# A change to a kernel

A Trainium2 kernel in raw Bass. Each change is traced through the code before it is run; then its result is given, and at the end why.

## The inputs

From the reference program:

~~~python
D_MODEL = 1024
BATCH = 1
SEQ = 512
DEPTH = 1
N_META = 16
HEAD_DIM = 64
SWA_Q_HEADS = D_MODEL // (2 * HEAD_DIM)
SWA_KV_HEADS = max(SWA_Q_HEADS // 4, 1)
SWA_GROUP = SWA_Q_HEADS // SWA_KV_HEADS
FOX_HEADS = D_MODEL // (2 * HEAD_DIM)
SWA_Q_W = SWA_Q_HEADS * HEAD_DIM
SWA_KV_W = SWA_KV_HEADS * HEAD_DIM
FOX_W = FOX_HEADS * HEAD_DIM
D_MIX = SWA_Q_W + FOX_W
OFF_QA = SWA_Q_W
OFF_KA = OFF_QA + SWA_KV_W
OFF_VA = OFF_KA + SWA_KV_W
OFF_QB = OFF_VA + FOX_W
OFF_KB = OFF_QB + FOX_W
OFF_VB = OFF_KB + FOX_W
D_PROJ = OFF_VB + FOX_HEADS
WINDOW = 128
BLOCK = 128
N_BUCKETS = 32
MAX_DISTANCE = 128
D_FF = -(-8 * D_MODEL // (3 * 256)) * 256
EPS = 1e-6
NEG_INF = -1e30
DEPTH_2 = 2
CONF_WIDTH = 512
CONF_KERNEL = 31
SC_WIDTH = 512
SC_KERNEL = 3
MLA_HEADS = 8
QK_NOPE = 64
QK_ROPE = 32
V_HEAD = 64
Q_LORA = 384
KV_LORA = 256
MLA_WIDTH = MLA_HEADS * V_HEAD
ROPE_THETA = 10000.0
Q_BLOCK = 128
N_BRANCH = 3
LN_EPS = 1e-5
RMS_EPS = 1e-6
ADA_SCALE = 0.5
def setup_inputs(seed=0):
    out = dict(first_inputs(seed))
    for name, value in second_inputs(seed + 1).items():
        if name != "x":
            out[name + "_2"] = value
    return out
def setup_inputs(seed=0):
    import zlib
    import numpy as np
    out = dict(_drawn_inputs(seed))
    spreads = {}
    factors = {'sinks': 8.0,
     'b_ada_2': 4.742,
     'conv_a_w_2': 3.335,
     'conv_a_b_2': 8.0,
     'ln_a_g_2': 8.0,
     'ln_a_b_2': 8.0,
     'w_a_out_2': 3.112,
     'q_norm_g_2': 8.0,
     'kv_norm_g_2': 8.0,
     'w_uq_2': 8.0,
     'w_ukv_2': 5.327,
     'w_c_out_2': 5.282}
    for name, (base, spread) in spreads.items():
        noise = np.random.default_rng([zlib.crc32(name.encode()), seed]).standard_normal(out[name].shape)
        drawn = base * np.exp(spread * noise) if base else spread * noise
        out[name] = __import__('jax').numpy.asarray(drawn.astype(out[name].dtype))
    for name, factor in factors.items():
        out[name] = (out[name] * factor).astype(out[name].dtype)
    return out
~~~

## The kernel

This version passes the check below. Parts that the changes do not touch are left out, as marked.

~~~python
import math
from contextlib import ExitStack
import numpy as np
import concourse.bass as bass
from concourse import mybir
ALU = mybir.AluOpType
ACT = mybir.ActivationFunctionType
AX = mybir.AxisListType
F32 = mybir.dt.float32
F32R = mybir.dt.float32r
I32 = mybir.dt.int32
P = 128
T = 512
NM = 16
D = 1024
KD = D // P
DH = 64
HEADS = 8
FF = 2816
KF = FF // P
NB = T // P
LAYERS = 2
CA, TAPS, CB = 512, 31, 3
KC = CA // P
BIG = 1e30
DEEPNORM_ALPHA = (2 * LAYERS) ** 0.25
MLA_SCALE = (64 + 32) ** -0.5
TWO_PI_1 = 6.28125
TWO_PI_2 = float(np.float32(int((2 * math.pi - TWO_PI_1) * 2 ** 20) / 2 ** 20))
TWO_PI_3 = 2 * math.pi - TWO_PI_1 - TWO_PI_2
ROUND = 1.5 * 2 ** 23
SLOT = 2048
NBUF = 3
S_IN, S_OUT, S_GU, S_DOWN = 0, 9, 13, 35
SLOTS1 = 46
L_BANK1 = 3 + 2 + 4 + 4 + 6
L_LAT, L_CG, L_UQ, L_UKV, L_A, L_B, L_M, L_WO = 0, 3, 5, 7, 8, 14, 22, 40
SLOTS2 = 44
N_SLOTS = SLOTS1 + LAYERS * SLOTS2
ROW_W, ROW_M = 384, 272
ROW = ROW_W + ROW_M
V_BADA, V_CAW = 0, 24
V_CAB = V_CAW + KC * TAPS
V_LAG, V_LAB = V_CAB + KC, V_CAB + 2 * KC
V_CBW = V_LAB + KC
V_QG = V_CBW + KC * CB
V_KG = V_QG + 3
V_LG, V_LB = V_KG + 2, V_KG + 2 + KD
NV2 = V_LB + KD
def tri(b):
    return b * (b + 1) // 2
class Tally:
    def __init__(self, base=0):
        self.base, self.n = base, 0
    def add(self, k=1):
        self.n += k
    def val(self, extra=0):
        return self.base + (self.n + extra)
class Fills:
    def __init__(self, base0=0, base1=0):
        self.f = [Tally(base0), Tally(base1)]
    def take(self, b):
        self.f[b].add()
        return self.f[b].val()
class Chain:
    def __init__(self, eng, sem, base=0):
        self.eng, self.sem, self.base, self.n = eng, sem, base, 0
    def mark(self, ins):
        ins.then_inc(self.sem, 1)
        self.n += 1
        return self.n
    def need(self, mark):
        self.eng.wait_ge(self.sem, self.base + mark)
    def link(self, ins):
        self.need(self.mark(ins))
TF1, TF2 = 3 + NB + 1 + 3 + 6 + 6 + KF + KD - 1, 68
FILL1 = (5 + 3 + 4 + 4 + KF + 1, 4 + 3 + 4 + 4 + KF + 1)
FILL2 = 56
EARLY = KD // 2
SQ1, SQ2 = 4 * KD, 5 + 2 * KC + EARLY + KD
SPREADS1 = 4
SQUARES2 = 5 + KC + KD + 2
# ... lines 83 to 88 stand in the diff
S_Q2, S_QA, S_OF, S_OW = 6, 7, 9, 11
Q2_TILES, QA_TILES, OF_TILES = 2, 4, 8
DENSE_STEPS = KD * (Q2_TILES + QA_TILES) + 4 * OF_TILES
FIRST_STEPS = 7
def dense_until(j):
    return FIRST_STEPS + -(-(j + 1) * (DENSE_STEPS - FIRST_STEPS) // BATCHES)
def dense_step(i):
    n1 = KD * (Q2_TILES + QA_TILES)
    if i < n1:
        t = i // KD
        return t, i % KD, KD, S_Q2 + t // 2, t % 2
    t = (i - n1) // 4
    return Q2_TILES + QA_TILES + t, (i - n1) % 4, 4, S_OF + t // 4, t % 4
def tiles_ended(j):
    return [dense_step(i)[0] for i in range(dense_until(j - 1), dense_until(j))
            if dense_step(i)[1] == dense_step(i)[2] - 1]
SPLITS = {j0 + k: (g, k) for j0, g in ((2, 8), (9, 9), (15, 10), (22, 11), (27, 12)) for k in range(4)}
def batch_head(j):
    return 2 * (j // 4) + j % 2
def batch_blocks(j):
    first = j // 2 % 2 == 0
    if j < FOX_BATCHES:
        return (0, 3) if first else (1, 2)
    return (0, 1) if first else (2, 3)
def batch_keys(j, b):
    return NM + P * (b + 1 if j < FOX_BATCHES else min(b, 1) + 1)
def batch_columns(j):
    first, second = batch_blocks(j)
    n1, n2 = batch_keys(j, first), batch_keys(j, second)
    c2 = T - NM if j < FOX_BATCHES and second == 3 else T
    return ((first, n1, 0, 0), (second, n2, c2, n1))
def batch_turned(j):
    first, second = batch_blocks(j)
    if j >= FOX_BATCHES:
        return ((0, 0), (1, 0), (1, 1)) if second == 1 else ((2, 1), (2, 2), (3, 2), (3, 3))
    if second == 3:
        return ((0, 0), (3, 0), (3, 1), (3, 2), (3, 3))
    return ((1, 0), (2, 0), (1, 1), (2, 1), (2, 2))
def program(nc, a, out):
    ctx = ExitStack()
    with ctx:
        base = (nc.sbuf_base + 31) // 32 * 32
        at = [base]
        def sb_at(name, shape, dt, offset):
            assert offset + 4 * int(np.prod(shape[1:])) <= nc.sbuf_usable_end // 32 * 32, name
            return nc.alloc_sbuf_tensor_at(name, shape, dt, offset=offset)
        def sb(name, shape, dt=F32, offset=None):
            if offset is not None:
                at[0] = offset
            t = sb_at(name, shape, dt, at[0])
            at[0] += (4 * int(np.prod(shape[1:])) + 31) // 32 * 32
            return t
        def sem(name):
            return ctx.enter_context(nc.semaphore(name))
        h = sb("h", [P, KD, T])
        o_xh = at[0]
        Xh1 = sb("Xh1", [P, KD, NM + T], F32R)
        Xh = sb_at("Xh", [P, KD, T], F32R, o_xh)
        o_xl = at[0]
        Xl1 = sb("Xl1", [P, KD, NM + T], F32R)
        Xf1 = sb_at("Xf1", [P, KD, NM + T], F32, o_xl)
        Xl = sb_at("Xl", [P, KD, T], F32R, o_xl)
        Xf = sb_at("Xf", [P, KD, T], F32, o_xl)
        o_wlo = at[0]
        w_raw = sb("w_raw", [P, NBUF, SLOT])
        w_lo = sb_at("w_lo", [P, NBUF, SLOT], F32R, o_wlo)
        o_whi = at[0]
        w_hi = sb("w_hi", [P, NBUF, SLOT], F32R)
        ident = sb("ident", [P, P])
        ones = sb("ones", [P, P])
        mask = sb("mask", [P, NM + 384 + P])
        vec1 = sb("vec1", [P, 4 * KD])
        vec2 = sb("vec2", [P, LAYERS, NV2])
        ropec = sb("ropec", [P, 4])
        ada = sb("ada", [P, LAYERS * 24])
        eps = sb("eps", [P, 2])
        pos = sb_at("pos", [P, T], I32, at[0])
        rope_q = sb("rope_q", [P, T])
        o_sq = at[0]
        sq = sb("sq", [P, 2, T])
        acc = sb("acc", [P, T])
        R = sb("R", [P, T])
# ... lines 171 to 257 left out
        sig = sq[:, 0, :]
# ... lines 259 to 282 left out
        ps = ctx.enter_context(nc.psum_tensor("ps", [P, 8 * T], F32))
        def bank(b, n=T, p0=0, p1=P, c0=0):
# ... lines 285 to 302 left out
        bank_read = [sem("bank_read0"), sem("bank_read1")]
        sq_ready = sem("sq_ready")
        sq_added = sem("sq_added")
        sum_full = sem("sum_full")
        diag_done = sem("diag_done")
        r_spread = sem("r_spread")
        mean_added = sem("mean_added")
        mean_full = sem("mean_full")
# ... lines 311 to 316 left out
        rt_done = sem("rt_done")
# ... lines 318 to 387 left out
        h_scaled = sem("h_scaled")
# ... lines 389 to 408 left out
        def _(pool):
# ... lines 410 to 422 left out
            def add_up(n, norm, tiles):
                if not (isinstance(norm, int) and norm == 0):
                    pool.wait_ge(consts_in, 16 * N_CONST)
                    pool.wait_ge(sum_full, norm)
# ... lines 427 to 429 left out
                nc.gpsimd.tensor_tensor(acc[:, :], first, second, ALU.add).then_inc(sq_added, 2)
                for j, (src, ready, count) in enumerate(tiles[2:]):
                    pool.wait_ge(ready, count)
                    pool.wait_ge(sq_added, n + (j + 2))
                    nc.gpsimd.tensor_tensor(acc[:, :], acc[:, :], src, ALU.add).then_inc(sq_added, 1)
            def squares(k0, n, ready):
                return [(sq[:, (k0 + j) % 2, :], sq_ready, ready + (j + 1)) for j in range(n)]
# ... lines 437 to 463 left out
            for L in range(LAYERS):
                n, norm = SQ1 + SQ2 * L, NORM1 + NORM2 * L
                nsq = SQ1 + SQUARES2 * L
# ... lines 467 to 470 left out
                pool.wait_ge(sq_added, n + 5)
# ... lines 472 to 477 left out
                add_up(n + (5 + 2 * KC), norm + 4,
                       [(h[:, j, :], bank_read[j % 2], FILL1[j % 2] + FILL2 * L + (FILL2 - 5 + j // 2 + 1))
                        for j in range(EARLY)])
                add_up(n + (5 + 2 * KC + EARLY), norm + 5, squares(0, KD - 2, nsq + (5 + KC)))
                pool.wait_ge(sum_full, norm + 7)
                pool.sem_inc(sq_added, 2)
        @block.tensor
        def _(pe):
# ... lines 486 to 514 left out
            def sums(norm, n_added):
                pe.wait_ge(sq_added, n_added)
                if not (isinstance(norm, int) and norm == 0):
                    pe.wait_ge(rt_done, norm)
                nc.tensor.matmul(bank(B_ST), ones[:, :], acc[:, :], start=True, stop=True).then_inc(sum_full, 1)
            def token_sums(norm, n_added, late, b):
                pe.wait_ge(sq_added, n_added)
                if norm:
                    pe.wait_ge(rt_done, norm)
                for t in range(NB):
                    last = nc.tensor.matmul(bank(b, 1, c0=t), acc[:, t * P:(t + 1) * P], ones[:, 0:1], start=t == 0,
                                            stop=not late and t == NB - 1)
                for i in late:
                    pe.wait_ge(sq_ready, KD * norm + i + 1)
                    for t in range(NB):
                        last = nc.tensor.matmul(bank(b, 1, c0=t), sq[:, i % 2, t * P:(t + 1) * P], ones[:, 0:1],
                                                start=False, stop=i == KD - 1 and t == NB - 1)
                last.then_inc(sum_full, 1)
# ... lines 533 to 781 left out
                    whi, wlo = w(S_OW + 1, k * T + j * P)
                    last = mm3(bank(j), whi, wlo, oh[4 + k], ol[4 + k], k == 0, k == 3)
                last.then_inc(slot_done if j == 3 else tile_full, 1)
            def two_slots(g, ready, b0, norm=None):
                split_ready(g)
                for k in range(KD):
                    pe.wait_ge(lo_done, ready + k + 1)
                    if norm is not None and k == KD - 1:
                        token_sums(norm, (norm + 1) * KD, (), B_ST)
                    for i in range(4):
                        if i == 2:
                            split_ready(g + 1, k // 2)
                        if norm is not None and k == KD - 1 and i == 3:
                            spread(norm + 1, B_O)
                        whi, wlo = w(g + i // 2, k * 2 * P + i % 2 * P)
                        last = mm3(bank(b0 + i), whi, wlo, Xh[:, k, :], Xl[:, k, :], k == 0, k == KD - 1)
                        if k == KD - 1:
                            last.then_inc(tile_full if i % 2 == 0 else slot_done, 1)
            keep_busy(2, bank(B_O), T)
            token_sums(1, 2 * KD - 1, (KD - 1,), B_ST)
            keep_busy(1, bank(B_O), T)
            spread(2, 5)
            keep_busy(3, bank(B_O), T)
            for b in range(2):
                wait_fill(fills, b)
            two_slots(S_GU, KD, 0, norm=2)
            for b in range(2):
                fills.f[b].add(1)
            for g in range(S_GU + 2, S_DOWN):
                split_ready(g)
                for j in range(2):
                    pe.wait_ge(bank_read[j], fills.f[j].val(-1))
                    fills.take(j)
                    for k in range(KD):
                        whi, wlo = w(g, k * 2 * P + j * P)
                        last = mm3(bank(2 * ((g - S_GU) % 2) + j), whi, wlo, Xh[:, k, :], Xl[:, k, :],
                                   k == 0, k == KD - 1)
                    last.then_inc(tile_full if j == 0 else slot_done, 1)
            def down_bank(j):
                if j in (0, 2):
                    pe.wait_ge(bank_read[0], fills.f[0].val())
                if j == 1:
                    pe.wait_ge(bank_read[1], fills.f[1].val(-1))
                if j in (6, 3):
                    pe.wait_ge(bank_read[1], fills.f[1].val())
            def down_slot(q):
                g = S_DOWN + q
                split_ready(g)
                def product(kk, j):
                    r = 2 * (q % 2) + kk
                    whi, wlo = w(g, kk * D + j * P)
                    return mm3(bank(j), whi, wlo, act_h[:, r, :], act_l[:, r, :],
                               q == 0 and kk == 0, q == KF // 2 - 1 and kk == 1)
                if q < KF // 2 - 1:
                    for kk in range(2):
                        pe.wait_ge(al_done, 2 * q + kk + 1)
                        for j in (4, 5, 7, 0, 1, 2, 6, 3):
                            if q == 0 and kk == 0:
                                down_bank(j)
                            last = product(kk, j)
                    last.then_inc(slot_done, 1)
                else:
                    pe.wait_ge(al_done, 2 * q + 2)
                    for j in range(KD):
                        product(0, j)
                        product(1, j).then_inc(tile_full if j < KD - 1 else slot_done, 1)
            pe.wait_ge(rt_done, 3)
            for q in range(KF // 2):
                down_slot(q)
            for b in range(2):
                fills.take(b)
                wait_fill(fills, b)
                fills.f[b].n -= 1
            token_sums(3, 4 * KD - 2, (KD - 2, KD - 1), 0)
            keep_busy(1, bank(1), T)
            spread(4, 1)
            keep_busy(3, bank(0), T)
            assert (fills.f[0].n, fills.f[1].n) == FILL1, (fills.f[0].n, fills.f[1].n)
            def block_sums(b, src, c, start, stop=False):
                for t in range(2):
# ... lines 862 to 883 stand in the diff
                    for t in range(2):
                        last = nc.tensor.matmul(bank(B_O + c, P, c0=HC * i + P * t), ones[:, :],
                                                tmp[:, i, HC * c + t * P:HC * c + (t + 1) * P], start=True, stop=True)
                last.then_inc(r_spread, 1)
            for L in range(LAYERS):
                fills = Fills(FILL1[0] + FILL2 * L, FILL1[1] + FILL2 * L)
                G = SLOTS1 + SLOTS2 * L
                nsum = NORM1 + NORM2 * L
                nadd = SQ1 + SQ2 * L
                split0 = SP1 - KD + SP2 * L
                if L == 0:
                    for b in range(2):
                        wait_fill(fills, b)
                    split_ready(G)
                    for k in range(KD):
                        pe.wait_ge(x_lo, k + 1)
                        for i in range(4):
                            if i == 2:
                                split_ready(G + 1, k // 2)
                            whi, wlo = w(G + i // 2, k * 2 * P + i % 2 * P)
                            last = mm3(bank(2 + i), whi, wlo, Xh[:, k, :], Xl[:, k, :], k == 0, k == KD - 1)
                            if k == KD - 1:
                                last.then_inc(tile_full if i % 2 == 0 else slot_done, 1)
                else:
                    for b in range(2):
                        fills.take(b)
                    split_ready(G)
                    for c in range(2):
                        cs = slice(HC * c, HC * (c + 1))
# ... lines 913 to 919 stand in the diff
                                if c == 0 and i == 2:
                                    split_ready(G + 1, k // 2)
                                whi, wlo = w(G + i // 2, k * 2 * P + i % 2 * P)
                                last = mm3(bank(2 + i, HC, c0=HC * c), whi, wlo, Xh[:, k, cs], Xl[:, k, cs],
                                           k == 0, k == KD - 1)
                                if c == 1 and k == KD - 1:
                                    last.then_inc(tile_full if i % 2 == 0 else slot_done, 1)
                split_ready(G + 2)
                for j in range(2):
                    fills.f[j].add(2)
                    for k in range(KD):
                        whi, wlo = w(G + 2, k * 2 * P + j * P)
                        last = mm3(bank(LAT_BANK[4 + j]), whi, wlo, Xh[:, k, :], Xl[:, k, :], k == 0, k == KD - 1)
                    last.then_inc(tile_full if j == 0 else slot_done, 1)
                    if j == 0:
                        sums(nsum, nadd + 3)
                pair_slot(G + L_CG, fills)
                sums(nsum + 1, nadd + 5)
                pair_slot(G + (L_CG + 1), fills)
                for s in range(2):
                    g = G + (L_UQ + s)
                    split_ready(g)
                    if s == 0:
                        pe.wait_ge(lo_done, split0 + (KD + 3))
                    for j in range(4):
                        wait_fill(fills, j % 2, 0 if s == 0 and j < 2 else 1)
                        for k in range(3):
                            whi, wlo = w(g, k * 4 * P + j * P)
                            last = mm3(bank(j), whi, wlo, lat_h[:, k, :], lat_l[:, k, :], k == 0, k == 2)
                        last.then_inc(slot_done if j == 3 else tile_full, 1)
                g = G + L_UKV
                split_ready(g)
                pe.wait_ge(lo_done, split0 + (KD + 5))
                for j in range(4):
                    wait_fill(fills, j % 2, 0 if j < 2 else 1)
                    for k in range(2):
                        whi, wlo = w(g, k * 4 * P + j * P)
                        last = mm3(bank(j), whi, wlo, lat_h[:, 3 + k, :], lat_l[:, 3 + k, :], k == 0, k == 1)
                    last.then_inc(tile_full, 1)
                for t in range(NB):
                    wait_fill(fills, t % 2, 1)
                    for k in range(2):
                        whi, wlo = w(g, D + k * T, T)
                        last = mm3(bank(VC_BANK[t]), lat_h[:, 3 + k, t * P:(t + 1) * P], lat_l[:, 3 + k, t * P:(t + 1) * P],
                                   whi, wlo, k == 0, k == 1)
                    last.then_inc(slot_done if t == NB - 1 else tile_full, 1)
                U0 = NB * HEADS * L
                for b in range(2):
                    pe.wait_ge(bank_read[b], fills.f[b].val(-1))
                pe.wait_ge(kpe_spread, L + 1)
                def half_slot(i, j):
                    if j == 0:
                        split_ready(G + (L_A + i))
                    pair_tile(G + (L_A + i), j, fills).then_inc(tile_full if j == 0 else slot_done, 1)
                for hd in range(HEADS):
                    for b in range(NB):
                        if hd:
                            pe.wait_ge(pt2_done, U0 + (NB * (hd - 1) + b + 1))
                        nc.tensor.matmul(bank(2 + b, P * (b + 1)), Q[:, hd, b * P:(b + 1) * P],
                                         K[:, hd, 0:P * (b + 1)], start=True, stop=True).then_inc(s2_full, 1)
                    half_slot(hd, 0)
                    for b in range(NB):
                        pe.wait_ge(p2_done, U0 + (NB * hd + b + 1))
                        for k in range(b + 1):
                            last = nc.tensor.transpose(bank(2 + b, P, c0=P * k),
                                                       Pc[:, P * (tri(b) + k):P * (tri(b) + k + 1)], ident[:, :])
                        last.then_inc(t2_full, 1)
                    half_slot(hd, 1)
                    if hd % 2 == 0:
                        continue
                    pe.wait_ge(pt2_done, U0 + NB * (hd + 1))
                    if hd > 1:
                        pe.wait_ge(t_ready, split0 + (KD + 5 + hd // 2))
                    for b in range(NB):
                        for k in range(b + 1):
                            for e in range(2):
                                last = nc.tensor.matmul(bank(B_O, P, DH * e, DH * (e + 1), c0=P * b),
                                                        Vc[:, k, DH * (hd - 1 + e):DH * (hd + e)],
                                                        PTc[e][:, P * (tri(b) + k):P * (tri(b) + k + 1)],
                                                        start=k == 0, stop=k == b)
                    last.then_inc(pv2_done, 1)
                for s in range(L_A + HEADS, L_M):
                    pair_slot(G + s, fills)
                def y_slot(s, yh, yl, ready, follows=False):
                    split_ready(G + s)
                    for j in range(4):
                        wait_fill(fills, j % 2, 1 if follows or j >= 2 else 0)
                        for k in range(KC):
                            if j == 0:
                                pe.wait_ge(lo_done, split0 + (ready - KC + 1 + k))
                            whi, wlo = w(G + s, k * 4 * P + j * P)
                            last = mm3(bank(j), whi, wlo, yh[:, k, :], yl[:, k, :], k == 0, k == KC - 1)
                        last.then_inc(slot_done if j == 3 else tile_full, 1)
                for br, (yh, yl) in enumerate(((yc_h, yc_l), (yb_h, yb_l))):
                    for half in range(2):
                        s = L_M + 6 * br + 3 * half
                        pair_slot(G + s, fills)
                        pair_slot(G + (s + 1), fills)
                        y_slot(s + 2, yh, yl, KD + 5 + KC * (br + 1))
                for s in range(4):
                    pair_slot(G + (L_M + 12 + s), fills)
                    if s < 2:
                        sums(nsum + (2 + s), nadd + (5 + KC * (s + 1)))
                for s in range(2):
                    y_slot(L_M + 16 + s, ya_h, ya_l, KD + 5 + 3 * KC, s == 1)
                for s in range(4):
                    g = G + (L_WO + s)
                    split_ready(g)
                    if s == 3:
                        continue
                    for j in range(2):
                        wait_fill(fills, j)
                        for k in range(KD):
                            if s == 0 and j == 0:
                                pe.wait_ge(lo_done, split0 + (KD + 5 + 3 * KC + k + 1))
                            if 2 * s + j == EARLY and k == KD - 1:
                                sums(nsum + 4, nadd + (5 + 2 * KC + EARLY))
                            whi, wlo = w(g, k * 2 * P + j * P)
                            last = mm3(bank(j), whi, wlo, Xh[:, k, :], Xl[:, k, :], k == 0, k == KD - 1)
                        last.then_inc(tile_full if j == 0 else slot_done, 1)
                for c in range(2):
                    cs = slice(HC * c, HC * (c + 1))
# ... lines 1042 to 1050 stand in the diff
                        last.then_inc(slot_done if c == 1 and j == 1 else tile_full, 1)
                if L + 1 == LAYERS:
                    half_sums(L, 1)
                    half_spread(L, 1)
                assert fills.f[0].n == FILL2 and fills.f[1].n == FILL2, (fills.f[0].n, fills.f[1].n)
        @block.scalar
        def _(sc):
            def act_(o_, i_, f, **kw):
                return nc.scalar.activation(o_, i_, f, **kw)
            def slot_hi(g, part=None):
                if g >= N_SLOTS:
                    return
                sc.wait_ge(w_landed[g % NBUF], 16 * (g // NBUF + 1))
                if g >= NBUF:
                    sc.wait_ge(slot_done, g - NBUF + 1)
                c = slice(0, SLOT) if part is None else slice(part * SLOT // 4, (part + 1) * SLOT // 4)
                last = act_(w_hi[:, g % NBUF, c], w_raw[:, g % NBUF, c], ACT.Copy)
                last.then_inc(w_hi_done, 4 if part is None else 1)
            def square(src, n, k, width=D):
                if not (isinstance(n, int) and n < 2):
                    sc.wait_ge(sq_added, n - 1)
                act_(sq[:, k % 2, :], src, ACT.Square, scale=width ** -0.5).then_inc(sq_ready, 1)
            def root(norm, e=0):
                sc.wait_ge(sum_full, norm + 1)
                act_(R[:, :], bank(B_ST), ACT.Sqrt, bias=eps[:, e:e + 1]).then_inc(rt_done, 1)
            def hi(dst, n, k, src=None):
                sc.wait_ge(t_ready, n + 1)
                act_(dst, tmp[:, k % 2, :] if src is None else src, ACT.Copy).then_inc(hi_done, 1)
            def full(tf, g, last):
                if last:
                    sc.wait_ge(slot_done, g + 1)
                else:
                    tf.add()
                    sc.wait_ge(tile_full, tf.val())
            tf = Tally()
            sc.dma_start(metaT[:, :, :], a["metaT"]).then_inc(meta_in, 16)
            sc.dma_start(wf[:, :, :], a["wf"]).then_inc(meta_in, 16)
            sc.dma_start(tab[0:32, :], a["rel_bias"]).then_inc(tables_in, 16)
            sc.dma_start(tab[32:33, :], a["outside"]).then_inc(tables_in, 16)
            sc.dma_start(onehot[:, :], a["onehot"]).then_inc(tables_in, 16)
            def bias_row(hd):
                sc.wait_ge(brow_full, hd + 1)
                act_(brow[:, hd, 0:ROW_W], bank(4, ROW_W), ACT.Copy)
                act_(brow[:, hd, ROW_W:ROW], bank(5, ROW_M), ACT.Copy).then_inc(brow_done, 1)
            def token_root(norm, b):
                sc.wait_ge(sum_full, norm + 1)
                act_(rs[:, :], bank(b, NB), ACT.Sqrt, bias=eps[:, 0:1]).then_inc(rt_done, 1)
            sc.wait_ge(init_done, 1)
            act_(warm[:, :], eps[:, 0:1], ACT.Sqrt)
            for j in range(KD):
                sc.wait_ge(x_in[j // 2], 16)
                square(h[:, j, :], j, j)
                if j == 1:
                    sc.wait_ge(meta_in, 32)
                    act_(sqm[:, :, :], metaT[:, :, :], ACT.Square, scale=D ** -0.5).then_inc(meta_sq, 1)
                    act_(wf_hi[:, :, :], wf[:, :, :], ACT.Copy).then_inc(wf_ready, 1)
                if j == 5:
                    sc.wait_ge(meta_full, 1)
                    act_(Rm[:, :], bank(B_O, NM), ACT.Sqrt, bias=eps[:, 0:1]).then_inc(meta_rt, 1)
            slot_hi(0, 0)
            token_root(0, B_ST)
            for part in range(1, 4):
                slot_hi(0, part)
            for j in range(KD):
                hi(Xh1[:, j, :], j, j, Xf1[:, j, :])
            slot_hi(1)
            HALF = (NM + T) // 2
            full(tf, 0, False)
            sc.wait_ge(pads_zero, 5)
            for kv in range(2):
                r = slice(DH * kv, DH * (kv + 1))
                act_(Ka[kv][r, 0:HALF], bank(0, HALF, DH * kv, DH * (kv + 1)), ACT.Copy)
                last = act_(Ka[kv][r, HALF:2 * HALF], bank(1, HALF, DH * kv, DH * (kv + 1)), ACT.Copy)
            last.then_inc(bank_read[0], 1)
            full(tf, 0, True)
            act_(va[:, 0:HALF], bank(2, HALF), ACT.Copy).then_inc(bank_read[1], 1)
            act_(va[:, HALF:2 * HALF], bank(3, HALF), ACT.Copy).then_inc(va_copied, 1)
            slot_hi(2)
            sc.wait_ge(logits_full, 1)
            act_(cum[:, 0:HALF], bank(B_O, HALF, 0, 8), ACT.Copy)
# ... lines 1131 to 1161 left out
            act_(rope_q[:, :], sq[:, 0, :], ACT.Sin).then_inc(rope_done, 1)
# ... lines 1163 to 1231 left out
            for s in range(S_OW, S_GU):
                for j in range(4):
                    full(tf, s, j == 3)
                    n = 4 * (s - S_OW) + j
                    sc.wait_ge(bank_read[j % 2], FILL1[j % 2] - KF - 4 + n // 2)
# ... lines 1237 to 1250 left out
            act_(R[:, :], bank(B_O), ACT.Copy).then_inc(r_copied, 1)
# ... lines 1252 to 1258 left out
            f0, f1 = FILL1[0] - KF, FILL1[1] - KF
# ... lines 1260 to 1268 left out
            sc.wait_ge(bank_read[1], FILL1[1] - 1)
# ... lines 1270 to 1287 left out
            for L in range(LAYERS):
# ... lines 1289 to 1291 left out
                nsum = NORM1 + NORM2 * L
                nadd = SQ1 + SQ2 * L
                b1 = FILL1[1] + FILL2 * L
# ... lines 1295 to 1396 left out
                for s in range(4):
# ... lines 1398 to 1401 left out
                    if s == 0:
                        for t in range(KC):
                            sc.wait_ge(zc_ready, (KC + EARLY) * L + (t + 1))
# ... lines 1405 to 1423 left out
                done = [FILL1[b] + FILL2 * (L + 1) for b in range(2)]
                nq = nadd + (5 + 2 * KC + EARLY)
                def centred_square(j):
                    if j < EARLY:
                        sc.wait_ge(zc_ready, (KC + EARLY) * L + (KC + j + 1))
# ... lines 1429 to 1431 left out
                def half_square(j, c):
                    cs = slice(HC * c, HC * (c + 1))
                    sc.wait_ge(bank_read[j % 2], done[j % 2] - 1 + c)
                    sc.wait_ge(sq_added, nq + (j - 1))
                    act_(sq[:, j % 2, cs], h[:, j, cs], ACT.Square, scale=D ** -0.5).then_inc(sq_ready, 1)
                def half_root(c):
                    sc.wait_ge(var_done, 2 * L + c + 1)
                    act_(rs[:, 2 * c:2 * c + 2], var[:, 2 * c:2 * c + 2], ACT.Sqrt, bias=eps[:, 1:2]).then_inc(rt_done, 1)
# ... lines 1440 to 1476 left out
        def _(ve):
# ... lines 1478 to 1495 left out
            def split(items, n0, k0):
                for i, (pre, _, _) in enumerate(items):
                    if not (isinstance(n0, int) and n0 + i < 2):
                        ve.wait_ge(lo_done, n0 + (i - 1))
                    pre(tmp[:, (k0 + i) % 2, :]).then_inc(t_ready, 1)
                    if i:
                        rest(n0 + (i - 1), k0 + i - 1, items[i - 1][1], items[i - 1][2])
                rest(n0 + (len(items) - 1), k0 + len(items) - 1, items[-1][1], items[-1][2])
            def split_input(pre, n0):
                for j in range(KD):
                    pre(Xf[:, j, :], j).then_inc(t_ready, 1)
                    if j:
                        rest(n0 + (j - 1), 0, Xh[:, j - 1, :], Xl[:, j - 1, :], src=Xf[:, j - 1, :])
                rest(n0 + (KD - 1), 0, Xh[:, KD - 1, :], Xl[:, KD - 1, :], src=Xf[:, KD - 1, :])
            def inv_root(norm):
                ve.wait_ge(rt_done, norm + 1)
                own.link(nc.vector.reciprocal(R[:, :], R[:, :]))
# ... lines 1513 to 1524 left out
            def token_roots(norm):
                ve.wait_ge(rt_done, norm + 1)
# ... lines 1527 to 1530 left out
            for j in range(1, KD):
                ve.wait_ge(sq_ready, j + 1)
                if j == 1:
                    tt(acc[:, :], sq[:, 0, :], sq[:, 1, :], ALU.add).then_inc(sq_added, 2)
# ... lines 1535 to 1537 left out
                else:
                    ve.wait_ge(sq_added, j)
                    tt(acc[:, :], acc[:, :], sq[:, j % 2, :], ALU.add).then_inc(sq_added, 1)
# ... lines 1541 to 1587 left out
            ang, cnt = sq[:, 0, :], sq[:, 1, :]
            ve.wait_ge(pos_in, 16)
            own.link(nc.vector.tensor_copy(R[:, :], pos[:, :]))
            own.link(ts(ang, R[:, :], ropec[:, 0:1], None, ALU.mult))
# ... lines 1592 to 1661 left out
            def add_y_square(j):
                ve.wait_ge(sq_ready, KD + j + 1)
                if j == 1:
                    ve.wait_ge(sum_full, 1)
                    tt(acc[:, :], sq[:, 0, :], sq[:, 1, :], ALU.add).then_inc(sq_added, 2)
                else:
                    ve.wait_ge(sq_added, KD + j)
                    tt(acc[:, :], acc[:, :], sq[:, j % 2, :], ALU.add).then_inc(sq_added, 1)
# ... lines 1670 to 1685 left out
            def add_square(j):
                ve.wait_ge(sq_ready, 2 * KD + j + 1)
                if j == 1:
                    tt(acc[:, :], sq[:, 0, :], sq[:, 1, :], ALU.add).then_inc(sq_added, 2)
                elif j > 1:
                    ve.wait_ge(sq_added, 2 * KD + j)
                    tt(acc[:, :], acc[:, :], sq[:, j % 2, :], ALU.add).then_inc(sq_added, 1)
            token_roots(1)
            ve.sem_inc(sq_added, 1)
# ... lines 1695 to 1721 left out
            for t in range(KF):
                full(tf, S_GU + t, False)
                b = 2 * (t % 2)
                tt(tmp[:, t % 2, :], bank(b), R[:, :], ALU.mult).then_inc(bank_read[0], 1)
# ... lines 1726 to 1728 left out
                own.link(tt(sgate[:, t % 2, :], sgate[:, t % 2, :], R[:, :], ALU.mult))
# ... lines 1730 to 1756 left out
            for j in range(1, KD - 2):
                ve.wait_ge(sq_ready, 3 * KD + j + 1)
                if j == 1:
                    tt(acc[:, :], sq[:, 0, :], sq[:, 1, :], ALU.add).then_inc(sq_added, 2)
                else:
                    ve.wait_ge(sq_added, 3 * KD + j)
                    tt(acc[:, :], acc[:, :], sq[:, j % 2, :], ALU.add).then_inc(sq_added, 1)
# ... lines 1764 to 1774 left out
            ve.sem_inc(sq_added, 2)
# ... lines 1776 to 1788 left out
            for L in range(LAYERS):
# ... lines 1790 to 1793 left out
                nsum = NORM1 + NORM2 * L
                bf = Fills(FILL1[0] + FILL2 * L, FILL1[1] + FILL2 * L)
# ... lines 1796 to 1810 left out
                def latents(norm, j0, j1, g0):
                    inv_root(norm)
                    split([((lambda o_, j=j: stt(o_, lat[:, j, :], vec(L, g0 + j - j0), R[:, :], ALU.mult, ALU.mult)),
# ... lines 1814 to 1956 left out
                for s in range(4):
# ... lines 1958 to 1962 left out
                    if s == 0:
                        ve.wait_ge(sum_full, nsum + 3)
# ... lines 1965 to 1967 left out
                        ve.wait_ge(zc_ready, (KC + EARLY) * L + KC)
                        ve.sem_inc(rt_done, 1)
                    if s == 1:
                        inv_root(nsum + 3)
                        next_lo(L_M + 15)
                        for t in range(KC):
                            tt(cacc[:, t, :], cacc[:, t, :], R[:, :], ALU.mult).then_inc(ln_mid, 1)
# ... lines 1975 to 1984 left out
                for s in range(4):
                    next_lo(L_WO + s + 1)
                    for j in range(2):
# ... lines 1988 to 1990 left out
                        if jj == EARLY:
                            ve.wait_ge(sum_full, nsum + 5)
                            for t in range(KD):
                                ins = stt(h[:, t, :], bank(B_ST), -1.0 / (EARLY * P), h[:, t, :], ALU.mult, ALU.add)
                                if t < EARLY:
                                    ins.then_inc(zc_ready, 1)
                            own.link(ins)
                            ve.sem_inc(rt_done, 1)
# ... lines 1999 to 2003 left out
                        if jj == EARLY + 1:
                            for b in range(2):
                                ve.wait_ge(bank_read[b], bf.f[b].val())
                            tt(R[:, :], h[:, jj - 1, :], h[:, jj, :], ALU.add).then_inc(mean_added, 1)
# ... lines 2008 to 2018 left out
                def half_mean(c):
                    two = slice(2 * c, 2 * c + 2)
                    mean_bank, var_bank = (3, 4) if c == 0 else (0, 1)
                    ve.wait_ge(mean_full, 2 * L + c + 1)
                    own.link(ts(delta[:, two], bank(mean_bank, 2), 1.0 / D, None, ALU.mult))
                    half_diag(0, c, delta)
                    own.link(tt(var[:, two], delta[:, two], delta[:, two], ALU.mult))
                    ve.wait_ge(sum_full, nsum + 6 + c)
                    tt(var[:, two], bank(var_bank, 2), var[:, two], ALU.subtract).then_inc(var_done, 1)
                def half_root(c):
                    two = slice(2 * c, 2 * c + 2)
                    ve.wait_ge(rt_done, nsum + 6 + c)
# ... lines 2031 to 2073 left out
                assert bf.f[0].n == FILL2 and bf.f[1].n == FILL2, (bf.f[0].n, bf.f[1].n)
# ... lines 2075 to 2216 left out
~~~

## The check

Each version is built for the chip and then run in the instruction-level simulator with its race detector on. The run must end, and the outputs must be finite and agree with the reference within bounds. A version can fail by a data race, a semaphore race, a deadlock, NaN or inf, wrong values, a read of memory that it has not written, or a refusal by the build. The simulator fills memory that was never written with NaN and refuses most reads of bytes that still belong to an earlier tile.

## Change 1, to the kernel above

~~~diff
--- before.py
+++ after.py
@@ -83,6 +83,7 @@
 NORM1, NORM2 = 4, 7
 SP1, SP2 = 2 * KD, 5 + 3 * KC + KD
 HC = T // 2
+SUM_STEPS = (1, 2, 4, 5, 6, 7)
 OWN1, OWN2 = 134, 199
 BATCHES = 2 * HEADS * 2
 FOX_BATCHES = BATCHES // 2
@@ -862,22 +863,29 @@
                     last = nc.tensor.matmul(bank(b, 1, c0=t), src[:, HC * c + t * P:HC * c + (t + 1) * P], ones[:, 0:1],
                                             start=start and t == 0, stop=stop and t == 1)
                 return last
+            def half_sum(L, c, i):
+                mean_bank, var_bank = (3, 4) if c == 0 else (0, 1)
+                if i == 0:
+                    pe.wait_ge(mean_added, L + 1)
+                    for b in range(2):
+                        pe.wait_ge(bank_read[b], FILL1[b] + FILL2 * (L + 1) - 2 + c)
+                    block_sums(mean_bank, R, c, True)
+                if i in (1, 2):
+                    pe.wait_ge(bank_read[i - 1], FILL1[i - 1] + FILL2 * (L + 1) - 1 + c)
+                    last = block_sums(mean_bank, h[:, KD - 3 + i, :], c, False, i == 2)
+                    if i == 2:
+                        last.then_inc(mean_full, 1)
+                if i in (3, 4):
+                    pe.wait_ge(sq_ready, SQ1 + SQUARES2 * (L + 1) - 6 + 2 * c + i)
+                    block_sums(var_bank, sq[:, i - 3, :], c, i == 3)
+                if i == 5:
+                    if c == 0:
+                        pe.wait_ge(sq_added, SQ1 + SQ2 * L + (5 + 2 * KC + EARLY + KD - 2))
+                        pe.wait_ge(rt_done, NORM1 + NORM2 * L + 5)
+                    block_sums(var_bank, acc, c, False, True).then_inc(sum_full, 1)
             def half_sums(L, c):
-                n0, n1 = (FILL1[b] + FILL2 * (L + 1) - 1 + c for b in range(2))
-                mean_bank, var_bank = (3, 4) if c == 0 else (0, 1)
-                pe.wait_ge(mean_added, L + 1)
-                pe.wait_ge(bank_read[0], n0)
-                pe.wait_ge(bank_read[1], n1)
-                block_sums(mean_bank, R, c, True)
-                block_sums(mean_bank, h[:, KD - 2, :], c, False)
-                block_sums(mean_bank, h[:, KD - 1, :], c, False, True).then_inc(mean_full, 1)
-                if c == 0:
-                    pe.wait_ge(sq_added, SQ1 + SQ2 * L + (5 + 2 * KC + EARLY + KD - 2))
-                    pe.wait_ge(rt_done, NORM1 + NORM2 * L + 5)
-                block_sums(var_bank, acc, c, True)
-                pe.wait_ge(sq_ready, SQ1 + SQUARES2 * (L + 1) - 2 + 2 * c)
-                block_sums(var_bank, sq[:, 0, :], c, False)
-                block_sums(var_bank, sq[:, 1, :], c, False, True).then_inc(sum_full, 1)
+                for i in range(6):
+                    half_sum(L, c, i)
             def half_spread(L, c):
                 pe.wait_ge(diag_done, SPREADS1 + 4 * L + 2 * c + 2)
                 for i in range(2):
@@ -913,7 +921,7 @@
                         for k in range(KD):
                             if c == 0 and k == 3:
                                 half_sums(L - 1, 1)
-                            if c == 0 and k == KD - 1:
+                            if c == 0 and k == KD - 3:
                                 half_spread(L - 1, 1)
                             pe.wait_ge(x_lo, KD + KD * c + k + 1)
                             for i in range(4):
@@ -1042,9 +1050,9 @@
                     for j in range(2):
                         wait_fill(fills, j)
                         for k in range(KD):
-                            if c == 1 and j == 0 and k == 5:
-                                half_sums(L, 0)
-                            if c == 1 and j == 1 and k == 3:
+                            if c == 1 and j == 0 and k in SUM_STEPS:
+                                half_sum(L, 0, SUM_STEPS.index(k))
+                            if c == 1 and j == 1 and k == 4:
                                 half_spread(L, 0)
                             whi, wlo = w(g, k * 2 * P + j * P)
                             last = mm3(bank(j, HC, c0=HC * c), whi, wlo, Xh[:, k, cs], Xl[:, k, cs], k == 0, k == KD - 1)
~~~

### Trace

1. Hunks in order.
- Constants: adds `SUM_STEPS = (1, 2, 4, 5, 6, 7)`, a Python tuple.
- `half_sums` is cut into `half_sum(L, c, i)`, i = 0..5. It touches mean/var banks (3, 4) for c = 0 and (0, 1) for c = 1, the sources `R`, `h`, `sq` and `acc`, and the semaphores `mean_added`, `bank_read`, `sq_ready`, `sq_added`, `rt_done`, `mean_full` and `sum_full`. The `acc` sum moves last.
- Next layer's first slot: `half_spread(L - 1, 1)` moves from k = 7 to k = 5.
- Last WO slot: the six pieces go to k = 1, 2, 4, 5, 6, 7 of c = 1, j = 0, and `half_spread(L, 0)` moves from k = 3 to k = 4 of j = 1.

2. Is every piece issued once? `SUM_STEPS.index(k)` gives 0..5 for k = 1, 2, 4, 5, 6, 7, all below KD = 8. For c = 1, `for i in range(6): half_sum(L, c, i)` issues all six. `mean_full` gets one increment (i == 2) and `sum_full` one (i == 5), as before, so all counts stay.

3. Start and stop flags. The mean bank starts with `block_sums(mean_bank, R, c, True)`, whose t = 0 matmul carries start. By the Trainium skill's PSUM page, that clears the bits of the whole bank in the quadrants written, so t = 1 overwrites column 1 and later pieces add. The var bank now starts at i = 3 (`i == 3` is the start argument) with `sq[:, 0, :]`, adds `sq[:, 1, :]` at i = 4, and adds `acc` at i = 5 with stop. Does the product tile in progress disturb them? For c = 0 it writes bank 0 while the sums use banks 3 and 4. In the next layer the products use banks 2 to 5 while the sums use 0 and 1. No two open groups share a bank, and the terms summed are unchanged.

4. Mean operands. i = 1 reads `h[:, KD - 3 + i, :]` = h[6], and i = 2 reads h[7]. The waits are `bank_read[i - 1]` at `FILL1 + FILL2 * (L + 1) - 1 + c`. The tail of each bank's count is tiles 0/1 at FILL2-4, 2/3 at -3, 4/5 at -2, half 0 of 6/7 at -1, and half 1 at 0. h[6] is on bank_read[0] and h[7] on bank_read[1], so both reads follow their writers. i = 0 reads `R`, which `mean_added` covers, since the vector engine writes h[4] + h[5] there with that increment.

5. Squares. The value is SQ1 + SQUARES2*(L+1) - 6 + 2c + i: for c = 0, -3 at i = 3 and -2 at i = 4; for c = 1, -1 and 0. The scalar engine's `half_square(j, c)` makes four final increments, and the old wait of -2 + 2c covered a pair, which fits tile 6 then tile 7 within each half. Each read has its own write before it. Slots: j = 6 uses sq[0] and j = 7 uses sq[1], matching `sq[:, i - 3, :]`.

6. Can `acc` be incomplete, or overwritten too soon? i = 5 for c = 0 waits `sq_added` for nq + 6. The pool's `squares(0, KD - 2, ...)` gives 2 + 4 = 6, so `acc` is complete. Reuse follows `pool.wait_ge(sum_full, norm + 7)`, which needs both halves. The `sq` reads come before that `sum_full` on the tensor queue, whose matmuls complete in program order according to the Trainium skill's TensorE page.

7. The `rt_done` wait formerly preceded the var bank's first write and now comes after i = 3 and i = 4. Does an early write to bank 4 meet the reader of `bank(B_ST)` which that count protected? i = 3 waits for `half_square(6, 0)`, which waits `bank_read[0]` at done - 1. The vector engine makes that increment after its centring loop and `own.link(ins)`. The chain orders the `B_ST` read first, whichever bank `B_ST` is.

8. i = 0 waits `bank_read[b]` at FILL - 2 + c, where the old code waited FILL - 1 + c. For c = 0 this is FILL - 2: tiles 4 and 5 have been evicted. Bank 3 was last filled by the y slots, whose reads have lower counts. Sound.

9. For c = 1 the wait is FILL - 1, and the write goes to bank 0, columns 0 and 1. Bank 0 also holds tile 6's second half in columns HC onward, whose read is count FILL. The columns are disjoint, but the Trainium skill's PSUM page says that a tensor write and a vector read in one bank and quadrant collide at any columns. The wait for FILL comes only at i = 1. Does another line order it?

10. In the last layer, `half_sums(L, 1)` follows the second-half products directly. Before it, at j = 1, k = 4, `half_spread(L, 0)` waits `diag_done` for half 0, including the diagonals that follow the vector engine's `half_root(0)`. If the vector engine evicts tile 6's second half before `half_root(0)`, its in-order queue makes bank 0 free by then. In the next layer, `pe.wait_ge(x_lo, KD + KD * c + k + 1)` at k = 0..2 adds a later requirement. The vector engine's order of these calls lies in the lines left out after 2031. The printed structure has `half_mean` end in `var_done` and `half_root` begin with a wait for the scalar root; tile 6's second half is finished by the tensor engine before j = 1 begins, so that gap is a possible place for the eviction. The printed lines do not decide it, so this stays open.

11. c = 1, i = 3 writes bank 1 after i = 2 waited `bank_read[1]` for FILL, so tile 7's second half is out. This closes.

12. Deadlock. The old code took all c = 0 waits at k = 5; the new ones at k = 1, 2, 4 need only `mean_added` and first-half evictions, whose products were issued before c = 1. Between k = 1 and k = 5 the tensor engine gives no tile increment that anything could need. The later pieces wait later than before. The spread at k = 5 in the next layer needs half 1's diagonals; between k = 5 and k = 7 the tensor engine makes no increment, so waiting earlier cannot close a cycle. The half 0 spread is one step later, still before its tile ends.

13. Early `mean_full`: the vector engine may read bank 3 while the tensor engine writes banks 0 and 4. Different banks, and `var_bank` is read only after `sum_full`. No collision.

14. Weighing: values, counts, flags and deadlock all close. The riskiest access is the c = 1 mean start into bank 0 under a wait one short of the last eviction. Only `diag_done` in `half_spread(L, 0)`, backed by the vector engine's queue order, can close it. If that order is otherwise, a PSUM bank conflict would be met first. The forecast leans to a pass, with that doubt kept.

Verdict before the run: it passes the check (chance of passing: 61 in 100).

### Result

The version failed with a data race.

~~~text
PsumBankConflict: PSUM bank conflict (core 0): PE WRITE(ps) and the earlier DVE READ(ps) both use PSUM bank 0, partitions 0-31, and nothing orders them: the earlier instruction is DVE instruction #1737 and engine PE is only synchronized with DVE instructions through #1736.
Prior Instruction I-14716 : DVE TensorScalarPtr wait:S[h_scaled]>=15 out=[dt.float32@h_49_set+3328:[[4096, 128], [1, 256]]] in=[dt.float32@ps_set+256:[[4096, 128], [1, 256]], dt.float32@ada_65_set+46:[[48, 128], [1, 1]], dt.float32@h_49_set+3328:[[4096, 128], [1, 256]]] op0=AluOpType.mult reverse0=False op1=AluOpType.add reverse1=False apply_transpose=False is_tensor_scalar_addr=False is_scalar_tensor_tensor=True is_tensor_tensor_scan=False negate_second_output=False  update:S[bank_read0]++1
Current Instruction I-9431 :  PE Matmult wait:S[bank_read1]>=149 out=[dt.float32@ps_set:[[4096, 128], [1, 1]]] in=[dt.float32@ones_60_set:[[128, 128], [1, 1]], dt.float32@R_71_set+256:[[512, 128], [1, 128]]] start_tensor_calc=True stop_tensor_calc=False tile_size=(128, 128) tile_position=(0, 0) 
~~~

## Trying a fix

Step 9 found it and step 10 left it open. The PE wait `bank_read1` >= 149 is FILL - 1 for L = 1, c = 1; DVE #1737 reads bank 0 from column 256 for tile 6's second half. The c = 1 start needs FILL.

~~~diff
--- before.py
+++ after.py
@@ -869,5 +869,5 @@
                     pe.wait_ge(mean_added, L + 1)
                     for b in range(2):
-                        pe.wait_ge(bank_read[b], FILL1[b] + FILL2 * (L + 1) - 2 + c)
+                        pe.wait_ge(bank_read[b], FILL1[b] + FILL2 * (L + 1) - 2 + 2 * c)
                     block_sums(mean_bank, R, c, True)
                 if i in (1, 2):
~~~

For c = 1 the wait becomes 151 and 150 in the last layer, the counts the old code used, so DVE #1737 precedes the write to bank 0. For c = 0 it stays FILL - 2 and the early start survives. The products of both halves are issued before the c = 1 sums, so no cycle appears. The remaining risk is a second fault in the last layer's closing sums, which the first one could hide. Chance of passing: 91 in 100.

The patched version passed the check.

The run confirms that the restored waits, 151 on `bank_read[0]` and 150 on `bank_read[1]`, remove the conflict and that no second fault followed. The patch cures the fault and keeps `- 2` for c = 0. The `bank_read[0]` half bears on bank 0; the wait on `bank_read[1]` for 150 is taken at i = 0 instead of i = 2. A simulator pass settles nothing about the chip.

## Why change 1 failed

The rule is the one that step 9 names: a tensor write and a vector read in one bank and quadrant collide at any columns, so a write to bank 0 must follow the last eviction from that bank.

Before the change, `pe.wait_ge(bank_read[0], n0)`, with n0 = 39 + 112 = 151 for L = 1, c = 1, stood before the first sum. The change asked for 150.

A chip could report `PSUM_COLLISION` and read wrong values if the two accesses overlap (not run).

The trace in hindsight. Step 9 had the fault: "The wait for FILL comes only at i = 1." Step 10 then let it go with "The printed lines do not decide it", and step 14 rested on "Only `diag_done` in `half_spread(L, 0)`, backed by the vector engine's queue order, can close it". That needed tile 6's second eviction to precede the work that `diag_done` signals, which no printed line says. The message shows that nothing waited on carried PE past #1736.

The printed code offered enough to forecast a race: in the last layer `half_sums(L, 1)` follows the second-half products with no `x_lo` wait in between, and the removed `n0` equalled the final count of `bank_read[0]` for c = 1. A count one lower than that of the last reader of the destination bank, with no printed wait covering the difference, should be forecast as a lost ordering; the vector engine's own order lies in the lines left out, and the message settles it.

The tails in step 4, the -3, -2, -1, 0 in step 5 and the six in step 6 recount correctly. Step 8 speaks of c = 0 alone, where the patched version keeps the lower wait and passes. A slip without effect is in step 12, "The later pieces wait later than before": i = 3 stands at k = 5, the step at which the old code waited.

To carry over. When a wait before a PSUM write is lowered because the write's source no longer needs it, recount it against the last reader of the destination bank, for each half separately, since disjoint columns of one bank still collide. If no printed wait covers that reader, forecast the conflict.
